# Rework of the kernel's opening: PE warm-up matmuls, one-pass v/sv projection over all eight PSUM banks, reordered w_in units, and the LRU rate on GpSimd

A Trainium2 kernel in Tile, reviewed for correctness before it was run.

## The reference

~~~python
import jax, jax.numpy as jnp
from jax import lax
import numpy as np
D_MODEL = 1024
BATCH = 1
SEQ = 512
DEPTH = 1
N_BRANCH = 4
BRANCH_W = D_MODEL // N_BRANCH
N_GROUPS = 4
GROUP_W = BRANCH_W // N_GROUPS
SHORTCONV_K = 3
GLA_CHUNK = 64
GLA_RANK = 16
GLA_TAU = 16.0
SGU_CHUNK = 128
LRU_CONV_K = 4
LRU_C = 8.0
N_MEM = 256
XA_HEADS = 4
XA_HEAD_DIM = D_MODEL // XA_HEADS
D_FF = ((8 * D_MODEL // 3 + 127) // 128) * 128
FFN_CONV_K = 3
N_NORMS = 7
EPS = 1e-6
IN_WIDTHS = (BRANCH_W, BRANCH_W, BRANCH_W,
             BRANCH_W, BRANCH_W, BRANCH_W, BRANCH_W, GLA_RANK,
             BRANCH_W, BRANCH_W,
             BRANCH_W, BRANCH_W)
D_IN = sum(IN_WIDTHS)
SPLIT_POINTS = tuple(int(v) for v in np.cumsum(IN_WIDTHS)[:-1])
kernel_name = 'hybrid_gated_parallel_mixer_trunk'
def rms_norm(x, g):
    xf = x.astype(jnp.float32)
    y = xf * lax.rsqrt(jnp.mean(xf * xf, axis=-1, keepdims=True) + EPS)
    return (y * g.astype(jnp.float32)).astype(x.dtype)
def layer_norm(x, g, b):
    xf = x.astype(jnp.float32)
    mu = jnp.mean(xf, axis=-1, keepdims=True)
    var = jnp.mean(jnp.square(xf - mu), axis=-1, keepdims=True)
    y = (xf - mu) * lax.rsqrt(var + EPS) * g.astype(jnp.float32) + b.astype(jnp.float32)
    return y.astype(x.dtype)
def causal_dwconv(x, w, b=None):
    k = w.shape[0]
    y = lax.conv_general_dilated(
        x, w[:, None, :].astype(x.dtype), window_strides=(1,), padding=[(k - 1, 0)],
        dimension_numbers=('NWC', 'WIO', 'NWC'), feature_group_count=x.shape[-1])
    if b is not None:
        y = y + b.astype(x.dtype)
    return y
def shortconv_branch(bg, cg, xin, conv_w):
    return bg * causal_dwconv(cg * xin, conv_w)
def gla_branch(q, k, v, r, a_lr, w_alpha, b_alpha, norm_g):
    bsz, s, _ = q.shape
    n = s // GLA_CHUNK
    def heads(t):
        return t.astype(jnp.float32).reshape(bsz, n, GLA_CHUNK, N_GROUPS, GROUP_W)
    qh = heads(q) * (GROUP_W ** -0.5)
    kh, vh = heads(k), heads(v)
    glog = jax.nn.log_sigmoid((a_lr @ w_alpha + b_alpha).astype(jnp.float32)) / GLA_TAU
    gcum = jnp.cumsum(heads(glog), axis=2)
    g_last = gcum[:, :, -1]
    q_dec = qh * jnp.exp(gcum)
    k_dec = kh * jnp.exp(-gcum)
    causal = jnp.tril(jnp.ones((GLA_CHUNK, GLA_CHUNK), dtype=bool))
    scores = jnp.where(causal, jnp.einsum('bnihd,bnjhd->bnhij', q_dec, k_dec), 0.0)
    o_intra = jnp.einsum('bnhij,bnjhv->bnihv', scores, vh)
    k_to_end = kh * jnp.exp(g_last[:, :, None] - gcum)
    kv = jnp.einsum('bnjhd,bnjhv->bnhdv', k_to_end, vh)
    def step(state, inp):
        decay, kv_n = inp
        return jnp.exp(decay)[..., None] * state + kv_n, state
    init = jnp.zeros((bsz, N_GROUPS, GROUP_W, GROUP_W), jnp.float32)
    _, s_prev = lax.scan(step, init, (jnp.moveaxis(g_last, 1, 0), jnp.moveaxis(kv, 1, 0)))
    s_prev = jnp.moveaxis(s_prev, 0, 1)
    o = o_intra + jnp.einsum('bnihd,bnhdv->bnihv', q_dec, s_prev)
    o = o * lax.rsqrt(jnp.mean(o * o, axis=-1, keepdims=True) + EPS)
    o = o.reshape(bsz, s, BRANCH_W) * norm_g.astype(jnp.float32)
    return o.astype(q.dtype) * jax.nn.silu(r)
def sgu_branch(u, v, ln_g, ln_b, w_s, b_s):
    bsz, s, _ = v.shape
    n = s // SGU_CHUNK
    vn = layer_norm(v, ln_g, ln_b).reshape(bsz, n, SGU_CHUNK, N_GROUPS, GROUP_W)
    mask = jnp.tril(jnp.ones((SGU_CHUNK, SGU_CHUNK), dtype=w_s.dtype))
    mixed = jnp.einsum('gij,bnjgc->bnigc', w_s * mask, vn) + b_s.T[:, :, None]
    return u * mixed.reshape(bsz, s, BRANCH_W)
def rglru_branch(xr, gate, conv_w, conv_b, w_a, b_a, w_x, b_x, lam):
    bsz, s, _ = xr.shape
    xc = causal_dwconv(xr, conv_w, conv_b)
    xg = xc.reshape(bsz, s, N_GROUPS, GROUP_W)
    r = jax.nn.sigmoid(jnp.einsum('bsgi,gio->bsgo', xg, w_a).reshape(bsz, s, BRANCH_W) + b_a)
    i = jax.nn.sigmoid(jnp.einsum('bsgi,gio->bsgo', xg, w_x).reshape(bsz, s, BRANCH_W) + b_x)
    log_a = -LRU_C * r.astype(jnp.float32) * jax.nn.softplus(-lam.astype(jnp.float32))
    a = jnp.exp(log_a)
    mult = jnp.sqrt(-jnp.expm1(2.0 * log_a))
    bx = mult * (i * xc).astype(jnp.float32)
    def combine(lft, rgt):
        a1, b1 = lft
        a2, b2 = rgt
        return a1 * a2, a2 * b1 + b2
    _, h = lax.associative_scan(combine, (a, bx), axis=1)
    return h.astype(xr.dtype) * jax.nn.gelu(gate)
def hybrid_mixer(h, w_in, sc_conv_w, gla_w_alpha, gla_b_alpha, gla_norm_g,
                 sgu_ln_g, sgu_ln_b, sgu_w, sgu_b,
                 lru_conv_w, lru_conv_b, lru_w_a, lru_b_a, lru_w_x, lru_b_x, lru_lambda,
                 w_gate, b_gate, w_branch, w_mix_out):
    bsz, s, _ = h.shape
    proj = h @ w_in
    (a_b, a_c, a_x, q, k, v, r, a_lr, su, sv, rx, rg) = jnp.split(proj, SPLIT_POINTS, axis=-1)
    ya = shortconv_branch(a_b, a_c, a_x, sc_conv_w)
    yb = gla_branch(q, k, v, r, a_lr, gla_w_alpha, gla_b_alpha, gla_norm_g)
    yc = sgu_branch(su, sv, sgu_ln_g, sgu_ln_b, sgu_w, sgu_b)
    yd = rglru_branch(rx, rg, lru_conv_w, lru_conv_b, lru_w_a, lru_b_a, lru_w_x, lru_b_x, lru_lambda)
    y_stack = jnp.stack([ya, yb, yc, yd], axis=2)
    branch = jnp.einsum('bskc,kcd->bskd', y_stack, w_branch)
    gates = jax.nn.sigmoid((h @ w_gate).reshape(bsz, s, N_BRANCH, D_MODEL) + b_gate)
    merged = jnp.sum(gates * branch, axis=2)
    return merged @ w_mix_out
def cross_attention(h, mem_n, wq, wkv, wo):
    bsz, s, _ = h.shape
    m = mem_n.shape[1]
    q = (h @ wq).reshape(bsz, s, XA_HEADS, XA_HEAD_DIM)
    k, v = jnp.split(mem_n @ wkv, 2, axis=-1)
    k = k.reshape(bsz, m, XA_HEADS, XA_HEAD_DIM)
    v = v.reshape(bsz, m, XA_HEADS, XA_HEAD_DIM)
    sc = jnp.einsum('bshd,bmhd->bhsm', q, k).astype(jnp.float32) * (XA_HEAD_DIM ** -0.5)
    p = jax.nn.softmax(sc, axis=-1).astype(v.dtype)
    o = jnp.einsum('bhsm,bmhd->bshd', p, v).reshape(bsz, s, D_MODEL)
    return o @ wo
def conv_ffn(h, w_up, conv_w, conv_b, w_down):
    up = causal_dwconv(h @ w_up, conv_w, conv_b)
    g, val = jnp.split(up, 2, axis=-1)
    return (jax.nn.gelu(g) * val) @ w_down
def setup_inputs(seed: int = 0) -> dict:
    key = jax.random.key(seed)
    ks = iter(jax.random.split(key, 40))
    L, D, W, G, C = DEPTH, D_MODEL, BRANCH_W, N_GROUPS, GROUP_W
    def nrm(shape, scale):
        return jax.random.normal(next(ks), shape, jnp.float32) * scale
    def gain(shape):
        return 1.0 + nrm(shape, 0.05)
    a8 = jax.random.uniform(next(ks), (L, W), jnp.float32, 0.9, 0.999)
    a_base = a8 ** (1.0 / LRU_C)
    lru_lambda = jnp.log(a_base) - jnp.log1p(-a_base)
    return {
        'x': nrm((BATCH, SEQ, D), 1.0),
        'mem': nrm((BATCH, N_MEM, D), 1.0),
        'norm_g': gain((L, N_NORMS, D)),
        'w_in': nrm((L, D, D_IN), D ** -0.5),
        'sc_conv_w': nrm((L, SHORTCONV_K, W), SHORTCONV_K ** -0.5),
        'gla_w_alpha': nrm((L, GLA_RANK, W), GLA_RANK ** -0.5),
        'gla_b_alpha': nrm((L, W), 0.5),
        'gla_norm_g': gain((L, W)),
        'sgu_ln_g': gain((L, W)),
        'sgu_ln_b': nrm((L, W), 0.02),
        'sgu_w': nrm((L, G, SGU_CHUNK, SGU_CHUNK), SGU_CHUNK ** -0.5),
        'sgu_b': 1.0 + nrm((L, G, SGU_CHUNK), 0.1),
        'lru_conv_w': nrm((L, LRU_CONV_K, W), LRU_CONV_K ** -0.5),
        'lru_conv_b': nrm((L, W), 0.02),
        'lru_w_a': nrm((L, G, C, C), C ** -0.5),
        'lru_b_a': nrm((L, W), 0.1),
        'lru_w_x': nrm((L, G, C, C), C ** -0.5),
        'lru_b_x': nrm((L, W), 0.1),
        'lru_lambda': lru_lambda,
        'w_gate': nrm((L, D, N_BRANCH * D), D ** -0.5),
        'b_gate': nrm((L, N_BRANCH, D), 0.1),
        'w_branch': nrm((L, N_BRANCH, W, D), W ** -0.5),
        'w_mix_out': nrm((L, D, D), D ** -0.5),
        'xa_wq': nrm((L, D, D), D ** -0.5),
        'xa_wkv': nrm((L, D, 2 * D), D ** -0.5),
        'xa_wo': nrm((L, D, D), D ** -0.5),
        'ffn_w_up': nrm((L, D, 2 * D_FF), D ** -0.5),
        'ffn_conv_w': nrm((L, FFN_CONV_K, 2 * D_FF), FFN_CONV_K ** -0.5),
        'ffn_conv_b': nrm((L, 2 * D_FF), 0.02),
        'ffn_w_down': nrm((L, D_FF, D), D_FF ** -0.5),
    }
def reference(x, mem, norm_g, w_in, sc_conv_w, gla_w_alpha, gla_b_alpha, gla_norm_g,
              sgu_ln_g, sgu_ln_b, sgu_w, sgu_b,
              lru_conv_w, lru_conv_b, lru_w_a, lru_b_a, lru_w_x, lru_b_x, lru_lambda,
              w_gate, b_gate, w_branch, w_mix_out, xa_wq, xa_wkv, xa_wo,
              ffn_w_up, ffn_conv_w, ffn_conv_b, ffn_w_down):
    for l in range(DEPTH):
        g = norm_g[l]
        h = rms_norm(x, g[0])
        y = hybrid_mixer(h, w_in[l], sc_conv_w[l], gla_w_alpha[l], gla_b_alpha[l], gla_norm_g[l],
                         sgu_ln_g[l], sgu_ln_b[l], sgu_w[l], sgu_b[l],
                         lru_conv_w[l], lru_conv_b[l], lru_w_a[l], lru_b_a[l], lru_w_x[l], lru_b_x[l],
                         lru_lambda[l], w_gate[l], b_gate[l], w_branch[l], w_mix_out[l])
        x = x + rms_norm(y, g[1])
        h = rms_norm(x, g[2])
        mem_n = rms_norm(mem, g[4])
        y = cross_attention(h, mem_n, xa_wq[l], xa_wkv[l], xa_wo[l])
        x = x + rms_norm(y, g[3])
        h = rms_norm(x, g[5])
        y = conv_ffn(h, ffn_w_up[l], ffn_conv_w[l], ffn_conv_b[l], ffn_w_down[l])
        x = x + rms_norm(y, g[6])
    return x
_drawn_inputs = setup_inputs
def setup_inputs(seed=0):
    import zlib
    import numpy as np
    out = dict(_drawn_inputs(seed))
    spreads = {}
    factors = {'gla_norm_g': 4.345,
     'sgu_ln_g': 3.545,
     'sgu_ln_b': 8.0,
     'lru_b_a': 8.0,
     'lru_b_x': 8.0,
     'ffn_conv_b': 4.104}
    for name, (base, spread) in spreads.items():
        noise = np.random.default_rng([zlib.crc32(name.encode()), seed]).standard_normal(out[name].shape)
        drawn = base * np.exp(spread * noise) if base else spread * noise
        out[name] = __import__('jax').numpy.asarray(drawn.astype(out[name].dtype))
    for name, factor in factors.items():
        out[name] = (out[name] * factor).astype(out[name].dtype)
    return out
~~~

## The kernel before

This version passed the check below.

Parts that the change does not touch are left out, as marked.

~~~python
from contextlib import ExitStack
import concourse.bass as bass
import concourse.tile as tile
from concourse import mybir
from concourse.masks import make_identity
from concourse._compat import with_exitstack
F32 = mybir.dt.float32
F32R = mybir.dt.float32r
I32 = mybir.dt.int32
AF = mybir.ActivationFunctionType
ALU = mybir.AluOpType
AX = mybir.AxisListType
PSUM = bass.MemoryType.PSUM
P = 128
S = 512
D = 1024
KT = D // P
FF = 2816
NF = FF // P
NMEM = 256
EPS = 1e-6
NSLOT = 76
LOOK = 2
_PAR = {}
_off = 0
for _n, _w in (("norm", 7 * KT), ("scw", 6), ("balpha", 2), ("glang", 2), ("lcw", 8), ("lcb", 2),
               ("lba", 2), ("lbx", 2), ("bgate", 32), ("fcw", 3 * 2 * NF), ("fcb", 2 * NF)):
    _PAR[_n] = _off
    _off += _w
NPAR = _off
@with_exitstack
def tile_trunk(ctx: ExitStack, tc: tile.TileContext, a: dict, out: bass.AP):
    nc = tc.nc
    cp = ctx.enter_context(tc.tile_pool(name="cp", bufs=1))
    sp = ctx.enter_context(tc.tile_pool(name="sp", bufs=1))
    wp = ctx.enter_context(tc.tile_pool(name="wp", bufs=1))
    tp = ctx.enter_context(tc.tile_pool(name="tp", bufs=2))
    pp = ctx.enter_context(tc.tile_pool(name="pp", bufs=1, space=PSUM))
    scalar, vector, gpsimd, tensor, sync = nc.scalar, nc.vector, nc.gpsimd, nc.tensor, nc.sync
    free = list(range(NSLOT))
    held = {}
    serial = [0]
    def get(name, dt=F32):
        i = free.pop(0)
        serial[0] += 1
        t = sp.tile([P, S], dt, tag=f"s{i}", name=f"{name}_{serial[0]}")
        held[id(t)] = (i, t)
        return t
    def put(*ts):
        for t in ts:
            free.append(held.pop(id(t))[0])
    def bank(tag, name):
        serial[0] += 1
        return pp.tile([P, S], F32, tag=tag, bufs={"A": 2, "B": 4, "C": 2}[tag], name=f"{name}_{serial[0]}")
    def load_unit(ap, n):
        serial[0] += 1
        raw = wp.tile([P, 1024], F32, tag="raw", bufs=4, name=f"raw_{serial[0]}")
        hi = wp.tile([P, 1024], F32R, tag="whi", bufs=4, name=f"whi_{serial[0]}")
        lo = wp.tile([P, 1024], F32R, tag="wlo", bufs=4, name=f"wlo_{serial[0]}")
        sync.dma_start(raw[:, :n], ap)
        scalar.copy(hi[:, :n], raw[:, :n])
        vector.tensor_tensor(lo[:, :n], raw[:, :n], hi[:, :n].bitcast(F32), op=ALU.subtract)
        return lambda c0, c1: (hi[:, c0:c1], lo[:, c0:c1])
    js = (0, NF, 1, NF + 1)
    order = (2, 3, 0, 1)
    plan = [(a["w_in"][i], 1024) for i in range(18)]
    for kb in order:
        for m in range(KT):
            plan += [(a["w_br"][kb * 2 + m // 4], 1024)] if m % 4 == 0 else []
            plan += [(a["w_gate"][kb * KT + m], 1024)]
    for nm in ("w_mix", "w_k", "w_v", "w_q"):
        plan += [(a[nm][m], 1024) for m in range(KT)]
    plan += [(a["w_o"][m], 1024) for m in range(4)]
    plan += [(a["w_up"][j], 1024) for j in js[:3]]
    for f in range(2, NF):
        plan += [(a["w_up"][f], 1024), (a["w_up"][NF + f], 1024)]
    NP = NF // 2
# ... lines 78 to 80 left out
    def prefetch(n):
        while len(loaded) < min(taken[0] + n, len(plan)):
            loaded.append(load_unit(*plan[len(loaded)]))
    def unit(ahead=LOOK):
        prefetch(1 + ahead)
        taken[0] += 1
        return loaded[taken[0] - 1]
    def unit_kept(ap, n=1024):
        serial[0] += 1
        raw = wp.tile([P, 1024], F32, tag="raw", bufs=4, name=f"raw_{serial[0]}")
        sync.dma_start(raw[:, :n], ap)
        ts = []
        for c in range(0, n, S):
            e = min(S, n - c)
            hi, lo = get("kwh", F32R), get("kwl", F32R)
            scalar.copy(hi[:, :e], raw[:, c:c + e])
            vector.tensor_tensor(lo[:, :e], raw[:, c:c + e], hi[:, :e].bitcast(F32), op=ALU.subtract)
            ts.append((hi, lo))
        def cols(c0, c1):
            hi, lo = ts[c0 // S]
            return hi[:, c0 % S:c0 % S + c1 - c0], lo[:, c0 % S:c0 % S + c1 - c0]
        return cols, [t for p in ts for t in p]
    def mm3(ps, w, x, first, last):
        tensor.matmul(ps, lhsT=w[0], rhs=x[0], start=first, stop=False)
        tensor.matmul(ps, lhsT=w[0], rhs=x[1], start=False, stop=False)
        tensor.matmul(ps, lhsT=w[1], rhs=x[0], start=False, stop=last)
    fibers = []
    def pump():
        if fibers:
            try:
                next(fibers[0])
            except StopIteration:
                fibers.pop(0)
    def drain():
        while fibers:
            pump()
    def dense(ps, wu, xs, width=P, base=0, first=True, last=True, tok=None):
        tok = slice(0, xs[0][0].shape[1]) if tok is None else tok
        n = len(xs)
        for k, (xh, xl) in enumerate(xs):
            c = base + k * width
            mm3(ps, wu(c, c + width), (xh[:, tok], xl[:, tok]), first and k == 0, last and k == n - 1)
            pump()
    def split(src, name, free_src=False):
        hi, lo = get(name + "h", F32R), get(name + "l", F32R)
        scalar.copy(hi, src)
        vector.tensor_tensor(lo, src, hi.bitcast(F32), op=ALU.subtract)
        if free_src:
            put(src)
        return hi, lo
    par = cp.tile([P, NPAR], F32, name="par")
    def pc(name, i):
        o = _PAR[name] + i
        return par[:, o:o + 1]
    def gcol(n, k):
        return pc("norm", n * KT + k)
    ident = cp.tile([P, P], F32, name="ident")
    make_identity(nc, ident)
    ones = cp.tile([P, 1], F32, name="ones")
    gpsimd.memset(ones, 1.0)
    epsc = cp.tile([P, 1], F32, name="epsc")
    gpsimd.memset(epsc, EPS)
    warm = tp.tile([P, 1], F32, tag="warm", bufs=1, name="warm")
    scalar.activation(warm, ones, AF.Sqrt)
    halfones = cp.tile([P, 2], F32, name="halfones")
    gpsimd.memset(halfones, 0.0)
    gpsimd.memset(halfones[0:64, 0:1], 1.0)
    gpsimd.memset(halfones[64:128, 1:2], 1.0)
    def rstd_tok(parts, name, red=None, width=D, t0=0, t1=4):
        red = ones if red is None else red
        w = red.shape[1]
        ps = bank("C", "sumtok")
        for t in range(t0, t1):
            for j, sq in enumerate(parts):
                tensor.matmul(ps[:, t * w:(t + 1) * w], lhsT=sq[:, t * P:(t + 1) * P], rhs=red,
                              start=j == 0, stop=j == len(parts) - 1)
        return rstd_of(ps, slice(t0 * w, t1 * w), name, width)
    def rstd_of(src, c, name, width=D):
        serial[0] += 1
        rs = tp.tile([P, 8], F32, tag="rs", bufs=4, name=f"{name}_{serial[0]}")
        scalar.activation(rs[:, c], src[:, c], AF.Sqrt, bias=epsc, scale=1.0 / width)
        vector.reciprocal(rs[:, c], rs[:, c])
        return rs
    class RowNorm:
        def __init__(self, src, n, name):
            self.src, self.n, self.name, self.todo = src, n, name, [(t, c) for t in range(n) for c in range(2)]
            self.parts = tp.tile([P, 2, 4], F32, tag="parts", bufs=2, name=f"{name}_parts")
        def step(self, count):
            for _ in range(count):
                t, c = self.todo.pop(0)
                row = get("row")
                sync.dma_start(row, self.src[t][:, c * S:(c + 1) * S])
                scalar.activation(row, row, AF.Square, accum_out=self.parts[:, c, t:t + 1])
                put(row)
        def rstd(self):
            self.step(len(self.todo))
            vector.tensor_add(self.parts[:, 0, 0:self.n], self.parts[:, 0, 0:self.n], self.parts[:, 1, 0:self.n])
            return rstd_of(self.parts[:, 0, :], slice(0, self.n), self.name)
    def bcast_tok(rs, w=1, t0=0, t1=4):
        ps = bank("C", "bctok")
        for t in range(t0, t1):
            for j in range(w):
                r = P // w
                tensor.matmul(ps[j * r:(j + 1) * r, t * P:(t + 1) * P],
                              lhsT=rs[:, t * w + j:t * w + j + 1].to_broadcast([P, r]), rhs=ident,
                              start=True, stop=True)
        return ps
    x = [get(f"x{k}") for k in range(KT)]
    VA = 256 + 16
    vps = [bank("B", f"va{t}") for t in range(4)]
    sps = [bank("A", f"sv{t}") for t in range(2)]
    gn0 = cp.tile([P, KT], F32, name="gn0")
    scalar.dma_start(gn0, a["par"][:, 0:KT])
    xg, svw = [], []
    xnorm = RowNorm(a["x_rows"], 4, "rs0")
    def rows(ps, k, wpair, tiles):
        for i, (xi, wi) in enumerate(((0, 0), (1, 0), (0, 1))):
            for bk, t in zip(ps, tiles):
                tensor.matmul(bk[:, 0:wpair[wi].shape[1]], lhsT=xg[k][xi][:, t * P:(t + 1) * P], rhs=wpair[wi],
                              start=k == 0 and i == 0, stop=k == KT - 1 and i == 2)
    for k in range(KT):
        sync.dma_start(x[k], a["xT"][k])
        raw = wp.tile([P, 1024], F32, tag="raw", bufs=4, name=f"rawv{k}")
        if k == 0:
            sync.dma_start(raw[:, 0:VA], a["w_vs"][k][:, 0:VA])
            sync.dma_start(raw[:, VA:VA + 256], a["w_vs"][k][:, VA:VA + 256])
        else:
            sync.dma_start(raw[:, 0:VA + 256], a["w_vs"][k])
        if k == 4:
            sync.dma_start(par, a["par"])
        hi, lo = get("xgh", F32R), get("xgl", F32R)
        scalar.activation(hi, x[k], AF.Copy, scale=gn0[:, k:k + 1])
        wh = wp.tile([P, 1024], F32R, tag="whi", bufs=4, name=f"whv{k}")
        wl = wp.tile([P, 1024], F32R, tag="wlo", bufs=4, name=f"wlv{k}")
        if k == 0:
            vector.tensor_copy(wh[:, 0:VA], raw[:, 0:VA])
        else:
            scalar.copy(wh[:, 0:VA], raw[:, 0:VA])
        vector.scalar_tensor_tensor(lo, x[k], gn0[:, k:k + 1], hi.bitcast(F32), op0=ALU.mult, op1=ALU.subtract)
        vector.tensor_tensor(wl[:, 0:VA], raw[:, 0:VA], wh[:, 0:VA].bitcast(F32), op=ALU.subtract)
        xg.append((hi, lo))
        if k % 2 == 0:
            svw.append((get("svwh", F32R), get("svwl", F32R)))
        c = slice((k % 2) * 256, (k % 2 + 1) * 256)
        sh, sl = svw[-1][0][:, c], svw[-1][1][:, c]
        scalar.copy(sh, raw[:, VA:VA + 256])
        vector.tensor_tensor(sl, raw[:, VA:VA + 256], sh.bitcast(F32), op=ALU.subtract)
        rows(vps, k, (wh[:, 0:VA], wl[:, 0:VA]), range(4))
        rows(sps, k, (sh, sl), (0, 1))
        xnorm.step((0, 0, 1, 1, 1, 1, 2, 2)[k])
    with tc.high_priority():
        rs0 = xnorm.rstd()
        rb0 = bcast_tok(rs0)
        rb0s = get("rb0s")
        scalar.copy(rb0s, rb0)
    prefetch(3)
    vt = [get("vt") for _ in range(2)]
    svt = [get("svt") for _ in range(2)]
    altok = tp.tile([P, 64], F32, tag="altok", bufs=1, name="altok")
    alps = bank("C", "alT")
    for t in range(2):
        c = slice((t % 2) * 256, (t % 2 + 1) * 256)
        scalar.activation(svt[0][:, c], sps[t][:, 0:256], AF.Copy, scale=rs0[:, t:t + 1])
    for t in range(4):
        scalar.activation(altok[:, t * 16:(t + 1) * 16], vps[t][:, 256:VA], AF.Copy, scale=rs0[:, t:t + 1])
    for t in range(4):
        c = slice((t % 2) * 256, (t % 2 + 1) * 256)
        scalar.activation(vt[t // 2][:, c], vps[t][:, 0:256], AF.Copy, scale=rs0[:, t:t + 1])
    for t in (2, 3):
        ps = bank("A", f"sv{t}")
        for k in range(KT):
            c = slice((k % 2) * 256, (k % 2 + 1) * 256)
            rows([ps], k, (svw[k // 2][0][:, c], svw[k // 2][1][:, c]), (t,))
        c = slice((t % 2) * 256, (t % 2 + 1) * 256)
        scalar.activation(svt[1][:, c], ps[:, 0:256], AF.Copy, scale=rs0[:, t:t + 1])
        if t == 2:
            for i in range(4):
                tensor.transpose(alps[0:16, i * P:(i + 1) * P], altok[:, i * 16:(i + 1) * 16], ident)
            alr = get("alr")
            vector.tensor_copy(alr[0:16, :], alps[0:16, :])
    for pair in svw:
        put(*pair)
    put(*x)
    def vtok(t, c0, c1):
        return vt[t // 2][:, (t % 2) * 256 + c0:(t % 2) * 256 + c1]
    lngb = get("lngb")
    sync.dma_start(lngb[:, 0:256], a["ln_g"].partition_broadcast(P))
    sync.dma_start(lngb[:, 256:512], a["ln_b"].partition_broadcast(P))
    sguw = get("sguw")
    sync.dma_start(sguw, a["sgu_wT"])
    gpsimd.affine_select(out=sguw.rearrange("p (g i) -> p g i", g=4), in_=sguw.rearrange("p (g i) -> p g i", g=4),
                         pattern=[[0, 4], [1, P]], compare_op=ALU.is_ge, fill=0.0, base=0, channel_multiplier=-1)
    sgub = get("sgub")
    for j in range(2):
        sync.dma_start(sgub[j * 64:(j + 1) * 64, 0:256].rearrange("p (g i) -> p g i", g=2),
                         a["sgu_b"][j::2].partition_broadcast(64))
    lruw = get("lruw")
    gpsimd.memset(lruw, 0.0)
    for wi, wn in enumerate(("lru_w_a", "lru_w_x")):
        for j in range(2):
            r = slice(j * 64, (j + 1) * 64)
            dst = lruw[r, wi * 256:(wi + 1) * 256].rearrange("p (g c) -> p g c", g=2)[:, :, j * 64:(j + 1) * 64]
            sync.dma_start(dst, a[wn][j::2].rearrange("g i o -> i g o"))
    walpha = cp.tile([16, 256], F32, name="walpha")
    gpsimd.dma_start(walpha, a["w_alpha"])
    scanm = get("scanm")
    gpsimd.memset(scanm, 1.0)
    gpsimd.memset(scanm.rearrange("p (n i) -> p n i", i=64)[:, :, 0:1], 0.0)
    causal = cp.tile([P, P], F32, name="causal")
    gpsimd.memset(causal, 0.0)
    for j in range(2):
        blk = causal[j * 64:(j + 1) * 64, j * 64:(j + 1) * 64]
        gpsimd.memset(blk, 1.0)
        gpsimd.affine_select(out=blk, in_=blk, pattern=[[1, 64]], compare_op=ALU.is_ge, fill=0.0, base=0,
                             channel_multiplier=-1)
    y = [[None] * 2 for _ in range(4)]
    R2 = range(2)
    def w_in(tag="A"):
        ps = bank(tag, "win")
        dense(ps, unit(), xg)
        return ps
    def normed(ps, name):
        t = get(name)
        vector.tensor_tensor(t, ps, rb0s, op=ALU.mult)
        return t
    mixed = []
    def sgu_fiber():
        vn = []
        for t in range(4):
            if t % 2 == 0:
                vnt = get("vn")
                vn.append(vnt)
            c = slice((t % 2) * 256, (t % 2 + 1) * 256)
            sv = svt[t // 2][:, c]
            st6 = tp.tile([P, 6], F32, tag="st6", name=f"st6_{t}")
            vector.bn_stats(st6, sv)
            mv = tp.tile([P, 2], F32, tag="mv", name=f"mv_{t}")
            vector.bn_aggr(mv, st6)
            sd = tp.tile([P, 1], F32, tag="sd", name=f"sd_{t}")
            scalar.activation(sd, mv[:, 1:2], AF.Sqrt, bias=epsc)
            vector.reciprocal(sd, sd)
            vector.tensor_scalar(vnt[:, c], sv, mv[:, 0:1], sd, op0=ALU.subtract, op1=ALU.mult)
            vector.tensor_mul(vnt[:, c], vnt[:, c], lngb[:, 0:256])
            vector.tensor_add(vnt[:, c], vnt[:, c], lngb[:, 256:512])
            yield
        put(*svt, lngb)
        for _ in range(3):
            yield
        mxs = [bank("C", "mx") for _ in R2]
        for p in R2:
            for t in range(4):
                for j in R2:
                    g = 2 * p + j
                    tensor.matmul(mxs[p][j * 64:(j + 1) * 64, t * P:(t + 1) * P],
                                  lhsT=vn[t // 2][:, (t % 2) * 256 + g * 64:(t % 2) * 256 + (g + 1) * 64],
                                  rhs=sguw[:, g * P:(g + 1) * P], start=True, stop=True)
        yield
        for p in R2:
            mx = mxs[p]
            yc = get("yc")
            vector.tensor_tensor(yc.rearrange("p (n i) -> p n i", n=4), mx.rearrange("p (n i) -> p n i", n=4),
                                 sgub[:, p * P:(p + 1) * P].unsqueeze(1).to_broadcast([P, 4, P]), op=ALU.add)
            vector.tensor_mul(yc, yc, rb0s)
            mixed.append(yc)
# ... lines 345 to 348 left out
    gl_dl = [tp.tile([P, 8], F32, tag="dl", name=f"dl{p}") for p in R2]
    gl_r = []
    def decay_fiber():
# ... lines 352 to 358 left out
        ee = wp.tile([P, 1024], F32, tag="raw", bufs=4, name="ee")
# ... lines 360 to 377 left out
    def gla_fiber(p):
# ... lines 379 to 384 left out
        for t in range(4):
            tt = slice(t * P, (t + 1) * P)
            for hh in R2:
                f = slice(hh * 64, hh * 64 + 64)
                tensor.matmul(sps2[hh][:, tt], lhsT=gl_k[p][f, tt], rhs=gl_q[p][f, tt], start=True, stop=True)
        yield
        st = []
        for hh in R2:
            sm = get("st")
            gpsimd.memset(sm, 0.0)
            vector.copy_predicated(sm.rearrange("p (n i) -> p n i", n=4),
                                   causal.bitcast(I32).unsqueeze(1).to_broadcast([P, 4, P]),
                                   sps2[hh].rearrange("p (n i) -> p n i", n=4))
            st.append(sm)
        ss = [get("ss") for _ in R2]
        for t in ss:
            gpsimd.memset(t, 0.0)
        for _ in range(3):
            yield
        kv = [bank("B", "kv0"), bank("B", "kv1")]
        for n in range(7):
            r = slice((n % 2) * 64, (n % 2) * 64 + 64)
            c = slice((n // 2) * P, (n // 2 + 1) * P)
            tensor.matmul(kv[n % 2][:, c], lhsT=ktt[r, c], rhs=vtok(n // 2, p * P, (p + 1) * P)[r, :],
                          start=True, stop=True)
        yield
        for n in range(7):
            for hh in R2:
                f = slice(hh * 64, hh * 64 + 64)
                def at(m):
                    return ss[m // 4][f, (m % 4) * P + hh * 64:(m % 4) * P + hh * 64 + 64]
                src = kv[n % 2][f, (n // 2) * P + hh * 64:(n // 2) * P + hh * 64 + 64]
                if n == 0:
                    vector.tensor_copy(at(1), src)
                else:
                    vector.scalar_tensor_tensor(at(n + 1), at(n), gl_dl[p][f, n:n + 1], src,
                                                op0=ALU.mult, op1=ALU.add)
            yield
        o_ps = bank("B", "o")
        for t in range(4):
            tt = slice(t * P, (t + 1) * P)
            for hh in R2:
                f = slice(hh * 64, hh * 64 + 64)
                tensor.matmul(o_ps[f, tt], lhsT=vtok(t, p * P + hh * 64, p * P + hh * 64 + 64),
                              rhs=st[hh][:, tt], start=t == 0, stop=False, skip_group_check=True)
        for _ in range(6):
            yield
        for n in range(1, 8):
            tensor.matmul(o_ps[:, n * 64:(n + 1) * 64], lhsT=ss[n // 4][:, (n % 4) * P:(n % 4 + 1) * P],
                          rhs=gl_q[p][:, n * 64:(n + 1) * 64], start=False, stop=n == 7, skip_group_check=True)
        yield
        sq = get("sq")
# ... lines 437 to 439 left out
        for t in range(4):
            tensor.matmul(ps[:, 2 * t:2 * t + 2], lhsT=sq[:, t * P:(t + 1) * P], rhs=halfones, start=True, stop=True)
        rs = tp.tile([P, 8], F32, tag="rsg", name=f"rsg{p}")
        scalar.activation(rs, ps[:, 0:8], AF.Sqrt, bias=epsc, scale=1.0 / 64.0)
        vector.reciprocal(rs, rs)
        rw = get("rw")
# ... lines 446 to 449 left out
        for t in range(4):
            tt = slice(t * P, (t + 1) * P)
            tensor.matmul(rb[:, tt], lhsT=rw[:, tt], rhs=ident, start=True, stop=True)
        yield
        scalar.copy(sq, rb)
        vector.scalar_tensor_tensor(sq, o_ps, pc("glang", p), sq, op0=ALU.mult, op1=ALU.mult)
        put(*st, ktt, *ss, rw, gl_q[p], gl_k[p], gl_kte[p])
        while len(gl_r) <= p:
            yield
        vector.tensor_mul(sq, sq, gl_r[p])
        put(gl_r[p])
        y[1][p] = split(sq, "yb", True)
    lam = cp.tile([P, 2], F32, name="lam")
    la = [tp.tile([P, 2], F32, tag=f"la{i}", bufs=1, name=f"la{i}") for i in range(5)]
    pos8, neg8 = la[3], la[4]
    def lru_rate():
        sync.dma_start(lam, a["lam"])
        scalar.activation(la[0], lam, AF.Abs)
        scalar.activation(la[0], la[0], AF.Exp, scale=-1.0)
        vector.tensor_scalar(la[1], la[0], 2.0, None, op0=ALU.add)
        vector.reciprocal(la[1], la[1])
        vector.tensor_mul(la[0], la[0], la[1])
        vector.tensor_mul(la[1], la[0], la[0])
        vector.tensor_scalar(la[2], la[1], 1.0 / 17.0, 1.0 / 15.0, op0=ALU.mult, op1=ALU.add)
        for c in (13.0, 11.0, 9.0, 7.0, 5.0, 3.0, 1.0):
            vector.tensor_mul(la[2], la[2], la[1])
            vector.tensor_scalar(la[2], la[2], 1.0 / c, None, op0=ALU.add)
        vector.tensor_mul(la[2], la[2], la[0])
        vector.tensor_scalar(la[1], lam, -1.0, 0.0, op0=ALU.mult, op1=ALU.max)
        vector.scalar_tensor_tensor(la[1], la[2], 2.0, la[1], op0=ALU.mult, op1=ALU.add)
        vector.tensor_scalar(pos8, la[1], 8.0, None, op0=ALU.mult)
        vector.tensor_scalar(neg8, la[1], -8.0, None, op0=ALU.mult)
    def conv(dst, src, taps, wname, stride, off, bias):
        scalar.activation(dst, src, AF.Identity, bias=bias, scale=pc(wname, (taps - 1) * stride + off))
        for s in range(1, taps):
            vector.scalar_tensor_tensor(dst[:, s:S], src[:, 0:S - s], pc(wname, (taps - 1 - s) * stride + off),
                                        dst[:, s:S], op0=ALU.mult, op1=ALU.add)
    lru_h, lru_g = [None] * 2, []
    def lru_fiber(p, rx):
        xc = get("xc")
        conv(xc, rx, 4, "lcw", 2, p, pc("lcb", p))
        yield
        gr, gi = bank("C", "gr"), bank("C", "gi")
        for i, ps in enumerate((gr, gi)):
            for t in R2:
                tt = slice(t * 256, (t + 1) * 256)
                tensor.matmul(ps[:, tt], lhsT=lruw[:, i * 256 + p * P:i * 256 + (p + 1) * P], rhs=xc[:, tt],
                              start=True, stop=True)
        yield
        rr, ii = rx, get("ii")
        scalar.activation(rr, gr, AF.Sigmoid, bias=pc("lba", p))
        scalar.activation(ii, gi, AF.Sigmoid, bias=pc("lbx", p))
        vector.tensor_mul(xc, xc, ii)
        av = get("av")
        scalar.activation(av, rr, AF.Exp, scale=neg8[:, p:p + 1])
        scalar.activation(rr, rr, AF.Tanh, scale=pos8[:, p:p + 1])
        vector.tensor_mul(ii, av, av)
        vector.scalar_tensor_tensor(ii, ii, 1.0, rr, op0=ALU.add, op1=ALU.mult)
        scalar.activation(ii, ii, AF.Sqrt)
        vector.tensor_mul(xc, xc, ii)
        vector.tensor_tensor_scan(rr, av, xc, 0.0, op0=ALU.mult, op1=ALU.add)
        put(xc, ii, av)
        while len(lru_g) <= p:
            yield
        gg = lru_g[p]
        vector.tensor_mul(gg, gg, rr)
        put(rr)
        y[3][p] = split(gg, "yd", True)
    fibers += [decay_fiber(), sgu_fiber()]
    for p in R2:
        kr = normed(w_in("AB"[p]), "kr")
        vector.tensor_mul(gl_kte[p], kr, gl_kte[p])
        vector.tensor_mul(gl_k[p], kr, gl_k[p])
        put(kr)
    drain()
    lru_rate()
    for p in R2:
        ps = w_in("B")
        vector.scalar_tensor_tensor(gl_q[p], ps, 0.125, gl_q[p], op0=ALU.mult, op1=ALU.mult)
    for p in R2:
        rx = normed(w_in(), "rx")
        fibers.append(lru_fiber(p, rx))
        if p == 0:
            fibers.append(gla_fiber(0))
    fibers.append(gla_fiber(1))
    for p in R2:
        ps = w_in()
        vector.tensor_tensor(mixed[p], ps, mixed[p], op=ALU.mult)
        y[2][p] = split(mixed[p], "yc", True)
    for p in R2:
        gg = normed(w_in(), "gg")
        scalar.activation(gg, gg, AF.Gelu_apprx_tanh)
        lru_g.append(gg)
    sc = [normed(w_in(), "ac") for _ in R2]
    for p in R2:
        vector.tensor_mul(sc[p], sc[p], rb0s)
        ps = w_in()
        vector.tensor_tensor(sc[p], ps, sc[p], op=ALU.mult)
        cv = get("cv")
        conv(cv, sc[p], 3, "scw", 2, p, 0.0)
        vector.tensor_mul(cv, cv, rb0s)
        put(sc[p])
        sc[p] = cv
    for p in R2:
        ps = w_in()
        vector.tensor_tensor(sc[p], ps, sc[p], op=ALU.mult)
        y[0][p] = split(sc[p], "ya", True)
    for p in R2:
        r = normed(w_in(), "r")
        sg = get("sg")
        scalar.activation(sg, r, AF.Sigmoid)
        vector.tensor_mul(sg, sg, r)
        put(r)
        gl_r.append(sg)
    acc = [None] * KT
    merged = []
    for ki, kb in enumerate(order):
        for m in range(KT):
            if m % 4 == 0:
                wb = unit()
            wg = unit()
            gp = bank("A", "gate")
            dense(gp, wg, xg)
            if kb == 1:
                drain()
            bp = bank("C", "br")
            dense(bp, wb, y[kb], base=(m % 4) * 256)
            sg = normed(gp, "sg")
            scalar.activation(sg, sg, AF.Sigmoid, bias=pc("bgate", kb * KT + m))
            vector.tensor_tensor(sg, bp, sg, op=ALU.mult)
            if ki == 0:
                acc[m] = sg
            else:
                vector.tensor_add(acc[m], acc[m], sg)
                put(sg)
                if ki == 3:
                    merged.append(split(acc[m], "mg", True))
        for p in range(2):
            put(*y[kb][p])
    for t in xg:
        put(*t)
    put(rb0s, lruw, *vt)
    mm = [get("mem") for _ in range(4)]
    for j in range(4):
        sync.dma_start(mm[j], a["memT"][j])
    rsm = RowNorm(a["mem_rows"], 2, "rsm").rstd()
    rbm = bcast_tok(rsm, t1=2)
    mem = []
    for j in range(4):
        for i in range(2):
            c = slice(i * 256, (i + 1) * 256)
            vector.scalar_tensor_tensor(mm[j][:, c], mm[j][:, c], gcol(4, 2 * j + i), rbm[:, 0:256],
                                        op0=ALU.mult, op1=ALU.mult)
        mem.append(split(mm[j], "mem", True))
    memk = [(mem[k // 2][0][:, (k % 2) * 256:(k % 2 + 1) * 256],
             mem[k // 2][1][:, (k % 2) * 256:(k % 2 + 1) * 256]) for k in range(KT)]
    LO, HI = slice(0, 256), slice(256, S)
    HALF = (slice(0, S), slice(S, D))
    T4 = range(4)
    def gains(n):
        g2 = [get("gain") for _ in range(2)]
        for c in range(2):
            sync.dma_start(g2[c], a["g_rows"][n, HALF[c]].partition_broadcast(P))
        return g2
    class TokNorm:
        def __init__(self, name):
            self.ss = tp.tile([P, 8], F32, tag="tss", bufs=6, name=f"ss_{name}")
            self.rs = tp.tile([P, 4], F32, tag="trs", bufs=6, name=f"rs_{name}")
        def square(self, src, t, c):
            sq = get("sq")
            scalar.activation(sq, src, AF.Square, accum_out=self.ss[:, c * 4 + t:c * 4 + t + 1])
            put(sq)
        def add(self, t0, t1):
            vector.tensor_add(self.rs[:, t0:t1], self.ss[:, t0:t1], self.ss[:, 4 + t0:4 + t1])
        def root(self, t0, t1):
            r = self.rs[:, t0:t1]
            scalar.activation(r, r, AF.Sqrt, bias=epsc, scale=1.0 / D)
            vector.reciprocal(r, r)
        def col(self, t):
# ... lines 629 to 637 left out
    for t in T4:
        for c in range(2):
            sync.dma_start(xt[t][c], a["x_rows"][t][:, HALF[c]])
    g1 = gains(1)
    n1, n2 = TokNorm("n1"), TokNorm("n2")
# ... lines 643 to 665 left out
    qs = cp.tile([P, 8], F32, name="qs")
# ... lines 667 to 717 left out
    def scores(hd, q):
        pr = [get("p"), get("p")]
        for t2 in range(2):
# ... lines 721 to 729 left out
            mx = tp.tile([P, 4], F32, tag="mx", bufs=4, name=f"mx_{serial[0]}")
# ... lines 731 to 854 left out
    def gate_up(cg, cv):
        scalar.activation(cg, cg, AF.Gelu_apprx_tanh)
        vector.tensor_mul(cg, cg, cv)
        put(cv)
        return split(cg, "g", True)
    ups = [bank("B", "up") for _ in js]
    for tok in (LO, HI):
        for k in range(KT):
            if tok == LO and k == KT - 2:
                turn3(2)
            for i in range(4):
                mm3(ups[i][:, tok], upw[i](k * P, (k + 1) * P), (h3[k][0][:, tok], h3[k][1][:, tok]),
                    k == 0, k == KT - 1)
    put(*upk[1])
    prefetch(3)
    g = [None] * NF
    for f in range(2, NF):
        cg = up(f)
# ... lines 873 to 882 left out
    def down_post(ps, t, c):
        n5.square(ps, t, c)
        if c == 1:
            n5.add(t, t + 1)
        yt[t][c] = get("yt")
        vector.tensor_tensor(yt[t][c], ps, g6[c], op=ALU.mult)
    def finish(t):
        n5.root(t, t + 1)
        for c in range(2):
            vector.scalar_tensor_tensor(yt[t][c], yt[t][c], n5.col(t), xt[t][c], op0=ALU.mult, op1=ALU.add)
            sync.dma_start(out[t][:, HALF[c]], yt[t][c])
        put(*yt[t])
    ps = [bank("B", "dn") for _ in range(4)]
    for fp in range(NP):
        tok_unit(ps, g, T4, fp, unit())
    for t in range(4):
        down_post(ps[t], t, 0)
        if t == 0:
            scalar.activation(warm, n5.ss[:, 0:1], AF.Sqrt, scale=0.0, bias=epsc)
    for ts, tag in (((0, 1), "A"), ((2, 3), "C")):
        ps = {t: bank(tag, "dn") for t in ts}
        wus = []
        for fp in range(NP):
            wus.append(unit(3 if fp < NP - 2 else 2))
            if fp < NP - 2:
                tok_unit(ps, g, ts, fp, wus[-1])
# ... lines 909 to 913 left out
def _layout(inp):
    import numpy as np
    i = {k: np.asarray(v) for k, v in inp.items()}
    def mt(w, width=P):
        k, m = w.shape
        return np.ascontiguousarray(
            w.reshape(k // P, P, m // width, width).transpose(2, 1, 0, 3).reshape(m // width, P, (k // P) * width))
    def cols(v):
        v = v.reshape(-1, v.shape[-1])
        return v.reshape(v.shape[0], -1, P).transpose(2, 0, 1).reshape(P, -1)
    d = {}
    d["xT"] = np.ascontiguousarray(i["x"][0].T).reshape(KT, P, S)
    d["memT"] = np.ascontiguousarray(
        i["mem"][0].T.reshape(4, 2, P, NMEM).transpose(0, 2, 1, 3)).reshape(4, P, 2 * NMEM)
    w = i["w_in"][0]
    names = ("ab", "ac", "ax", "q", "k", "v", "r", "alr", "su", "sv", "rx", "rg")
    widths = (256,) * 7 + (16,) + (256,) * 4
    seg, o = {}, 0
    for n, wd in zip(names, widths):
        seg[n] = w[:, o:o + wd]
        o += wd
    d["w_in"] = mt(np.concatenate([seg[n] for n in ("k", "q", "rx", "su", "rg", "ac", "ax", "ab", "r")], axis=1))
    d["x_rows"] = i["x"][0].reshape(4, P, D)
    d["mem_rows"] = i["mem"][0].reshape(2, P, D)
    def moving(w):
        k, m = w.shape
        return np.ascontiguousarray(
            w.reshape(k // 256, 2, P, m // S, S).transpose(3, 0, 2, 1, 4).reshape(-1, P, 2 * S))
    d["w_vs"] = np.concatenate([seg["v"], seg["alr"], seg["sv"]], axis=1).reshape(KT, P, 528)
    d["par"] = np.ascontiguousarray(np.concatenate([
        cols(i["norm_g"][0]), cols(i["sc_conv_w"][0]), cols(i["gla_b_alpha"]), cols(i["gla_norm_g"]),
        cols(i["lru_conv_w"][0]), cols(i["lru_conv_b"]), cols(i["lru_b_a"]), cols(i["lru_b_x"]),
        cols(i["b_gate"][0]), cols(i["ffn_conv_w"][0]), cols(i["ffn_conv_b"])], axis=1))
    d["lam"] = np.ascontiguousarray(cols(i["lru_lambda"]))
    d["ln_g"] = i["sgu_ln_g"][0]
    d["ln_b"] = i["sgu_ln_b"][0]
    d["sgu_wT"] = np.ascontiguousarray(i["sgu_w"][0].transpose(2, 0, 1)).reshape(P, S)
    d["sgu_b"] = i["sgu_b"][0]
    d["lru_w_a"] = i["lru_w_a"][0]
    d["lru_w_x"] = i["lru_w_x"][0]
    d["w_alpha"] = i["gla_w_alpha"][0]
    d["w_gate"] = mt(i["w_gate"][0])
    d["w_br"] = np.ascontiguousarray(
        i["w_branch"][0].reshape(4, 2, P, 2, 4, P).transpose(0, 3, 2, 4, 1, 5)).reshape(8, P, 1024)
    d["w_mix"] = moving(i["w_mix_out"][0])
    d["w_q"] = mt(i["xa_wq"][0])
    d["w_k"] = mt(i["xa_wkv"][0][:, :D])
    d["w_v"] = moving(i["xa_wkv"][0][:, D:])
    d["w_o"] = moving(i["xa_wo"][0])
    d["w_up"] = mt(i["ffn_w_up"][0])
    d["w_down"] = moving(i["ffn_w_down"][0])
    d["g_rows"] = i["norm_g"][0]
    return {k: np.ascontiguousarray(v) for k, v in d.items()}
def kernel(**inputs):
    import numpy as _np
# ... lines 969 to 974 left out
    for name, v in _layout(inputs).items():
        arrays[f"in_{name}"] = v
        args[name] = nc.dram_tensor(f"in_{name}", v.shape, _mybir.dt.from_np(v.dtype), kind="ExternalInput").ap()
    out = nc.dram_tensor("out_y", (S // P, P, D), F32, kind="ExternalOutput").ap()
# ... lines 979 to 983 left out
~~~

## The change

The change shortens the start of the kernel. Dummy matmuls keep the PE busy while the first DMAs land, the first weight tile and norm gain arrive in one small DMA, and all four token tiles of v, alpha and sv accumulate in a single pass over the eight k tiles. The `rg` and `r` projections move to the front, so the decay and SGU fibers run under them and the later LRU and GLA fibers never wait for their gates. The tiny softplus series for the LRU rate moves from VectorE to GpSimd.

~~~diff
--- before.py
+++ after.py
@@ -19,8 +19,9 @@
 NF = FF // P
 NMEM = 256
 EPS = 1e-6
 NSLOT = 76
+SPIN = 6
 LOOK = 2
 _PAR = {}
 _off = 0
 for _n, _w in (("norm", 7 * KT), ("scw", 6), ("balpha", 2), ("glang", 2), ("lcw", 8), ("lcb", 2),
@@ -133,8 +134,14 @@
         o = _PAR[name] + i
         return par[:, o:o + 1]
     def gcol(n, k):
         return pc("norm", n * KT + k)
+    idle = bank("C", "idle")
+    spin = get("spin", F32R)
+    vector.memset(spin.bitcast(F32), 1.0)
+    for _ in range(SPIN):
+        tensor.matmul(idle, lhsT=spin[:, 0:P], rhs=spin, start=True, stop=True)
+    put(spin)
     ident = cp.tile([P, P], F32, name="ident")
     make_identity(nc, ident)
     ones = cp.tile([P, 1], F32, name="ones")
     gpsimd.memset(ones, 1.0)
@@ -187,48 +194,53 @@
         return ps
     x = [get(f"x{k}") for k in range(KT)]
     VA = 256 + 16
     vps = [bank("B", f"va{t}") for t in range(4)]
-    sps = [bank("A", f"sv{t}") for t in range(2)]
-    gn0 = cp.tile([P, KT], F32, name="gn0")
-    scalar.dma_start(gn0, a["par"][:, 0:KT])
-    xg, svw = [], []
+    sps = [bank("CCAA"[t], f"sv{t}") for t in range(4)]
+    wg0 = cp.tile([P, VA + KT], F32, name="wg0")
+    gn0 = wg0[:, VA:VA + KT]
+    scalar.dma_start(wg0, a["w_vg"])
+    xg = []
     xnorm = RowNorm(a["x_rows"], 4, "rs0")
-    def rows(ps, k, wpair, tiles):
+    VS = VA + 256
+    def rows(ps, k, wpair):
         for i, (xi, wi) in enumerate(((0, 0), (1, 0), (0, 1))):
-            for bk, t in zip(ps, tiles):
-                tensor.matmul(bk[:, 0:wpair[wi].shape[1]], lhsT=xg[k][xi][:, t * P:(t + 1) * P], rhs=wpair[wi],
+            for t in range(4):
+                tensor.matmul(ps[t][:, 0:wpair[wi].shape[1]], lhsT=xg[k][xi][:, t * P:(t + 1) * P], rhs=wpair[wi],
                               start=k == 0 and i == 0, stop=k == KT - 1 and i == 2)
     for k in range(KT):
-        sync.dma_start(x[k], a["xT"][k])
         raw = wp.tile([P, 1024], F32, tag="raw", bufs=4, name=f"rawv{k}")
+        cuts = (slice(0, 256), slice(256, S)) if k == 0 else (slice(0, S),)
+        for c in cuts:
+            sync.dma_start(x[k][:, c], a["xT"][k][:, c])
         if k == 0:
-            sync.dma_start(raw[:, 0:VA], a["w_vs"][k][:, 0:VA])
-            sync.dma_start(raw[:, VA:VA + 256], a["w_vs"][k][:, VA:VA + 256])
+            sync.dma_start(raw[:, VA:VS], a["w_vs"][k][:, VA:VS])
         else:
-            sync.dma_start(raw[:, 0:VA + 256], a["w_vs"][k])
+            sync.dma_start(raw[:, 0:VS], a["w_vs"][k])
         if k == 4:
             sync.dma_start(par, a["par"])
         hi, lo = get("xgh", F32R), get("xgl", F32R)
-        scalar.activation(hi, x[k], AF.Copy, scale=gn0[:, k:k + 1])
+        for c in cuts:
+            scalar.activation(hi[:, c], x[k][:, c], AF.Copy, scale=gn0[:, k:k + 1])
         wh = wp.tile([P, 1024], F32R, tag="whi", bufs=4, name=f"whv{k}")
         wl = wp.tile([P, 1024], F32R, tag="wlo", bufs=4, name=f"wlv{k}")
         if k == 0:
-            vector.tensor_copy(wh[:, 0:VA], raw[:, 0:VA])
+            vector.tensor_copy(wh[:, 0:VA], wg0[:, 0:VA])
+            scalar.copy(wh[:, VA:VS], raw[:, VA:VS])
         else:
-            scalar.copy(wh[:, 0:VA], raw[:, 0:VA])
+            scalar.copy(wh[:, 0:VS], raw[:, 0:VS])
         vector.scalar_tensor_tensor(lo, x[k], gn0[:, k:k + 1], hi.bitcast(F32), op0=ALU.mult, op1=ALU.subtract)
-        vector.tensor_tensor(wl[:, 0:VA], raw[:, 0:VA], wh[:, 0:VA].bitcast(F32), op=ALU.subtract)
+        for c, src in (((0, VA), wg0), ((VA, VS), raw)) if k == 0 else (((0, VS), raw),):
+            vector.tensor_tensor(wl[:, c[0]:c[1]], src[:, c[0]:c[1]], wh[:, c[0]:c[1]].bitcast(F32), op=ALU.subtract)
         xg.append((hi, lo))
-        if k % 2 == 0:
-            svw.append((get("svwh", F32R), get("svwl", F32R)))
-        c = slice((k % 2) * 256, (k % 2 + 1) * 256)
-        sh, sl = svw[-1][0][:, c], svw[-1][1][:, c]
-        scalar.copy(sh, raw[:, VA:VA + 256])
-        vector.tensor_tensor(sl, raw[:, VA:VA + 256], sh.bitcast(F32), op=ALU.subtract)
-        rows(vps, k, (wh[:, 0:VA], wl[:, 0:VA]), range(4))
-        rows(sps, k, (sh, sl), (0, 1))
-        xnorm.step((0, 0, 1, 1, 1, 1, 2, 2)[k])
+        va, sv = (wh[:, 0:VA], wl[:, 0:VA]), (wh[:, VA:VS], wl[:, VA:VS])
+        if k < KT - 1:
+            rows(vps, k, va)
+            rows(sps, k, sv)
+        else:
+            rows(sps, k, sv)
+            rows(vps, k, va)
+    xnorm.step(8)
     with tc.high_priority():
         rs0 = xnorm.rstd()
         rb0 = bcast_tok(rs0)
         rb0s = get("rb0s")
@@ -236,31 +248,21 @@
     prefetch(3)
     vt = [get("vt") for _ in range(2)]
     svt = [get("svt") for _ in range(2)]
     altok = tp.tile([P, 64], F32, tag="altok", bufs=1, name="altok")
-    alps = bank("C", "alT")
-    for t in range(2):
+    for t in range(4):
         c = slice((t % 2) * 256, (t % 2 + 1) * 256)
-        scalar.activation(svt[0][:, c], sps[t][:, 0:256], AF.Copy, scale=rs0[:, t:t + 1])
+        scalar.activation(svt[t // 2][:, c], sps[t][:, 0:256], AF.Copy, scale=rs0[:, t:t + 1])
     for t in range(4):
         scalar.activation(altok[:, t * 16:(t + 1) * 16], vps[t][:, 256:VA], AF.Copy, scale=rs0[:, t:t + 1])
     for t in range(4):
         c = slice((t % 2) * 256, (t % 2 + 1) * 256)
         scalar.activation(vt[t // 2][:, c], vps[t][:, 0:256], AF.Copy, scale=rs0[:, t:t + 1])
-    for t in (2, 3):
-        ps = bank("A", f"sv{t}")
-        for k in range(KT):
-            c = slice((k % 2) * 256, (k % 2 + 1) * 256)
-            rows([ps], k, (svw[k // 2][0][:, c], svw[k // 2][1][:, c]), (t,))
-        c = slice((t % 2) * 256, (t % 2 + 1) * 256)
-        scalar.activation(svt[1][:, c], ps[:, 0:256], AF.Copy, scale=rs0[:, t:t + 1])
-        if t == 2:
-            for i in range(4):
-                tensor.transpose(alps[0:16, i * P:(i + 1) * P], altok[:, i * 16:(i + 1) * 16], ident)
-            alr = get("alr")
-            vector.tensor_copy(alr[0:16, :], alps[0:16, :])
-    for pair in svw:
-        put(*pair)
+    alps = bank("C", "alT")
+    for i in range(4):
+        tensor.transpose(alps[0:16, i * P:(i + 1) * P], altok[:, i * 16:(i + 1) * 16], ident)
+    alr = get("alr")
+    vector.tensor_copy(alr[0:16, :], alps[0:16, :])
     put(*x)
     def vtok(t, c0, c1):
         return vt[t // 2][:, (t % 2) * 256 + c0:(t % 2) * 256 + c1]
     lngb = get("lngb")
@@ -465,21 +467,22 @@
     def lru_rate():
         sync.dma_start(lam, a["lam"])
         scalar.activation(la[0], lam, AF.Abs)
         scalar.activation(la[0], la[0], AF.Exp, scale=-1.0)
-        vector.tensor_scalar(la[1], la[0], 2.0, None, op0=ALU.add)
+        gpsimd.tensor_scalar(la[1], la[0], 2.0, None, op0=ALU.add)
         vector.reciprocal(la[1], la[1])
-        vector.tensor_mul(la[0], la[0], la[1])
-        vector.tensor_mul(la[1], la[0], la[0])
-        vector.tensor_scalar(la[2], la[1], 1.0 / 17.0, 1.0 / 15.0, op0=ALU.mult, op1=ALU.add)
+        gpsimd.tensor_mul(la[0], la[0], la[1])
+        gpsimd.tensor_mul(la[1], la[0], la[0])
+        gpsimd.tensor_scalar(la[2], la[1], 1.0 / 17.0, 1.0 / 15.0, op0=ALU.mult, op1=ALU.add)
         for c in (13.0, 11.0, 9.0, 7.0, 5.0, 3.0, 1.0):
-            vector.tensor_mul(la[2], la[2], la[1])
-            vector.tensor_scalar(la[2], la[2], 1.0 / c, None, op0=ALU.add)
-        vector.tensor_mul(la[2], la[2], la[0])
-        vector.tensor_scalar(la[1], lam, -1.0, 0.0, op0=ALU.mult, op1=ALU.max)
-        vector.scalar_tensor_tensor(la[1], la[2], 2.0, la[1], op0=ALU.mult, op1=ALU.add)
-        vector.tensor_scalar(pos8, la[1], 8.0, None, op0=ALU.mult)
-        vector.tensor_scalar(neg8, la[1], -8.0, None, op0=ALU.mult)
+            gpsimd.tensor_mul(la[2], la[2], la[1])
+            gpsimd.tensor_scalar(la[2], la[2], 1.0 / c, None, op0=ALU.add)
+        gpsimd.tensor_mul(la[2], la[2], la[0])
+        gpsimd.tensor_scalar(la[1], lam, -1.0, 0.0, op0=ALU.mult, op1=ALU.max)
+        gpsimd.tensor_scalar(la[2], la[2], 2.0, None, op0=ALU.mult)
+        gpsimd.tensor_add(la[1], la[1], la[2])
+        gpsimd.tensor_scalar(pos8, la[1], 8.0, None, op0=ALU.mult)
+        gpsimd.tensor_scalar(neg8, la[1], -8.0, None, op0=ALU.mult)
     def conv(dst, src, taps, wname, stride, off, bias):
         scalar.activation(dst, src, AF.Identity, bias=bias, scale=pc(wname, (taps - 1) * stride + off))
         for s in range(1, taps):
             vector.scalar_tensor_tensor(dst[:, s:S], src[:, 0:S - s], pc(wname, (taps - 1 - s) * stride + off),
@@ -516,16 +519,27 @@
         put(rr)
         y[3][p] = split(gg, "yd", True)
     fibers += [decay_fiber(), sgu_fiber()]
     for p in R2:
+        gg = normed(w_in("AB"[p]), "gg")
+        scalar.activation(gg, gg, AF.Gelu_apprx_tanh)
+        lru_g.append(gg)
+    for p in R2:
+        r = normed(w_in("AB"[p]), "r")
+        sg = get("sg")
+        scalar.activation(sg, r, AF.Sigmoid)
+        vector.tensor_mul(sg, sg, r)
+        put(r)
+        gl_r.append(sg)
+    drain()
+    lru_rate()
+    for p in R2:
         kr = normed(w_in("AB"[p]), "kr")
         vector.tensor_mul(gl_kte[p], kr, gl_kte[p])
         vector.tensor_mul(gl_k[p], kr, gl_k[p])
         put(kr)
-    drain()
-    lru_rate()
     for p in R2:
-        ps = w_in("B")
+        ps = w_in("AB"[p])
         vector.scalar_tensor_tensor(gl_q[p], ps, 0.125, gl_q[p], op0=ALU.mult, op1=ALU.mult)
     for p in R2:
         rx = normed(w_in(), "rx")
         fibers.append(lru_fiber(p, rx))
@@ -535,12 +549,8 @@
     for p in R2:
         ps = w_in()
         vector.tensor_tensor(mixed[p], ps, mixed[p], op=ALU.mult)
         y[2][p] = split(mixed[p], "yc", True)
-    for p in R2:
-        gg = normed(w_in(), "gg")
-        scalar.activation(gg, gg, AF.Gelu_apprx_tanh)
-        lru_g.append(gg)
     sc = [normed(w_in(), "ac") for _ in R2]
     for p in R2:
         vector.tensor_mul(sc[p], sc[p], rb0s)
         ps = w_in()
@@ -553,15 +563,8 @@
     for p in R2:
         ps = w_in()
         vector.tensor_tensor(sc[p], ps, sc[p], op=ALU.mult)
         y[0][p] = split(sc[p], "ya", True)
-    for p in R2:
-        r = normed(w_in(), "r")
-        sg = get("sg")
-        scalar.activation(sg, r, AF.Sigmoid)
-        vector.tensor_mul(sg, sg, r)
-        put(r)
-        gl_r.append(sg)
     acc = [None] * KT
     merged = []
     for ki, kb in enumerate(order):
         for m in range(KT):
@@ -931,16 +934,17 @@
     seg, o = {}, 0
     for n, wd in zip(names, widths):
         seg[n] = w[:, o:o + wd]
         o += wd
-    d["w_in"] = mt(np.concatenate([seg[n] for n in ("k", "q", "rx", "su", "rg", "ac", "ax", "ab", "r")], axis=1))
+    d["w_in"] = mt(np.concatenate([seg[n] for n in ("rg", "r", "k", "q", "rx", "su", "ac", "ax", "ab")], axis=1))
     d["x_rows"] = i["x"][0].reshape(4, P, D)
     d["mem_rows"] = i["mem"][0].reshape(2, P, D)
     def moving(w):
         k, m = w.shape
         return np.ascontiguousarray(
             w.reshape(k // 256, 2, P, m // S, S).transpose(3, 0, 2, 1, 4).reshape(-1, P, 2 * S))
     d["w_vs"] = np.concatenate([seg["v"], seg["alr"], seg["sv"]], axis=1).reshape(KT, P, 528)
+    d["w_vg"] = np.concatenate([d["w_vs"][0][:, 0:272], cols(i["norm_g"][0])[:, 0:KT]], axis=1)
     d["par"] = np.ascontiguousarray(np.concatenate([
         cols(i["norm_g"][0]), cols(i["sc_conv_w"][0]), cols(i["gla_b_alpha"]), cols(i["gla_norm_g"]),
         cols(i["lru_conv_w"][0]), cols(i["lru_conv_b"]), cols(i["lru_b_a"]), cols(i["lru_b_x"]),
         cols(i["b_gate"][0]), cols(i["ffn_conv_w"][0]), cols(i["ffn_conv_b"])], axis=1))
~~~

## The check

The check is the build for the chip, then a run in the instruction-level simulator with its race detector on. The run must end, and the outputs must be finite and agree with the reference within bounds. The ways it can end:

A. it passes
B. a data race: two accesses to the same memory (SBUF, PSUM or DRAM) that nothing orders, a PSUM bank conflict among them
C. a semaphore race: a wait that different increments can meet, or an increment or clear that is not ordered with a wait and can change what the wait sees
D. deadlock or hang: instructions wait on each other for ever, whether the build finds the cycle, the simulator stops, or the run times out
E. NaN or inf turns up in an output or on the way
F. wrong values: finite, but they differ from the reference by more than the check allows
G. a read of memory that was never written or still holds another tile's data, or an access out of bounds
H. the build refuses the kernel: no space, an operand or instruction that the hardware rules do not allow, or a check of the builder such as low-precision accumulation
I. the chip stops the program with an error

## The review, before the run

**Warm-up operand (least trusted).** `vector.memset(spin.bitcast(F32), 1.0)` writes a tile that `tensor.matmul(idle, lhsT=spin[:, 0:P], rhs=spin, ...)` reads as F32R. Every other F32R operand here is written by an instruction whose output is itself F32R, such as `scalar.copy(hi, src)`. A build rule that wants rounded producers would refuse this one. The value 1.0 is exact in either format, so numerics are safe. Shapes match `dense`: 128 stationary columns, 512 moving, one bank.

**PSUM banks.** A has 2, B has 4, C has 2.
- `idle` takes a C bank, is never read, and is released after six closed matmuls.
- The loop then holds `vps` in 4 B, and `sps` from `"CCAA"[t]` in 2 C and 2 A: all eight banks.
- `bctok` is a third C tile, written in code order before `sv0` and `sv1` are read, so a slot cycle was considered. A C slot needs `scalar.activation(svt[t // 2][:, c], sps[t][:, 0:256], ...)`. That needs the finished matmuls, `rs0` and a fresh `svt` slot, and nothing from `rb0`.
- The high-priority `scalar.copy(rb0s, rb0)` is not ready until `bctok` is written, so ScalarE can take the `svt` copies first. `alT` follows `bctok` in tag order, and `bctok` needs nothing from it. No cycle.

**Accumulation groups.** In `rows`, `start=k == 0 and i == 0` fires once per bank and `stop=k == KT - 1 and i == 2` once. Each bank holds one group. Swapping the sv and va order at the last k is harmless.

**First-tile inputs.** At k=0 only `raw[:, VA:VS]` is loaded. `wh[:, 0:VA]` and `wl[:, 0:VA]` come from `wg0`, and the split loop pairs `(0, VA)` with `wg0`. Nothing reads `raw[:, 0:VA]` there. `w_vg` is [128, 272+8]. `cols(norm_g[0])[:, 0:KT]` is row 0, so `gn0` sees the old values. Both halves of `x[0]` and `hi` are written before `lo` reads them.

**SBUF space.** `sp` is 76 × 2 KiB and `wp` is 12 × 4 KiB, 200 KiB together against about 208 KiB usable (the Trainium skill's SBUF page). `wg0` replaces 32 bytes with 1120. The visible `cp` and `tp` tiles come to about 5 KiB before the change, so this fits unless omitted tiles are large.

**Slots.** `spin` is put after its last use, and the eight `svw` slots lose both `get` and `put`. Holding two `gg` and two `sg` earlier leaves the early phase far below 76. All reuse follows `put` in code order.

**Weight order.** `_layout` gives rg, r, k, q, rx, su, ac, ax, ab. The trunk consumes gg, r, kr, q, rx, mixed, ac, ax, ab, two units each: 18, as in `plan`.

**Fibers.** The gg and r units supply 32 pumps, and by the `drain()` after them decay and SGU are finished. `gl_k` and `gl_kte` are therefore complete before the `kr` products. `lru_rate()` precedes every `lru_fiber`. `lru_g` and `gl_r` are full before any wait such as `while len(gl_r) <= p`, so no fiber spins. Earlier completion lowers pressure in the gate phase.

**Row norm.** `xnorm.step(8)` consumes all eight entries, and `rstd` steps zero more. The squares still write distinct columns of `parts`.

**LRU rate on GpSimd.** All operands are SBUF [128, 2]. The fused `2*la[2] + la[1]` becomes a multiply and an add, and `la[1]` is overwritten only after the series is done with it. The formula is unchanged. The Pool reads after writes stay on the same partitions, and Tile supplies the waits.

**Races.** No manual semaphores or critical sections are added, and every access goes through tracked tiles.

The F32R producer is the one doubt no visible line closes. The existing `hi.bitcast(F32)` uses show only that reading such a view works.

A 66%, B 2%, C 1%, D 7%, E 1%, F 3%, G 2%, H 17%, I 1%.

Forecast: A

## The result

The version passed the check. It also gave the right result on a Trainium2 chip.

## Which parts matter

Each of these was run through the same check:

- the change without its part at lines 23 to 137 (from `LOOK = 2`) of the kernel before: passed the check

## Why

The version passed the check and gave the right result on a chip. It also passed without its warm-up part. The rest is a reading of why each risky place holds.

**Warm-up operand.** The tile comes from `get("spin", F32R)` and is written through a view, `vector.memset(spin.bitcast(F32), 1.0)`. `tensor.matmul(idle, lhsT=spin[:, 0:P], rhs=spin, start=True, stop=True)` then reads it as F32R. The pass shows that the build accepts this writer here. Nothing reads `idle`, so its contents cannot reach an output, and the run without this part fits that. The same pattern with a value that needs rounding was not run.

**Bank C.** This is the place where the change creates a new wait. Tag C has two slots. `idle` uses one and is finished after six matmuls. `sv0` and `sv1` then hold both C slots through the k loop.

In code order, the next first write to tag C is the matmul in `rb0 = bcast_tok(rs0)`. The reads that free a slot, `scalar.activation(svt[t // 2][:, c], sps[t][:, 0:256], AF.Copy, scale=rs0[:, t:t + 1])`, come after it. So the waiter stands before the release.

No cycle closes because those reads need only the finished `sps` matmuls, `rs0` and a slot for `svt`. `rs0` comes from `xnorm.rstd()`, which uses row DMAs, ScalarE and VectorE and no PSUM. `scalar.copy(rb0s, rb0)` is earlier in the code, but it is not ready while `rb0` is unwritten, and other ready work may go ahead of it. Had the `svt` copies used `rb0s` instead of `rs0`, each side would have needed the other.

**One pass over the weights.** `whi` and `wlo` rotate over four slots. The old code kept sv weights in `svw` because token tiles 2 and 3 came in a second pass. Now all eight banks accumulate in the same trip that writes `wh` and `wl`, so no later pass needs a rotated tile. Removing `svw` while a second pass after the loop still read `wh` and `wl` would have kept the first four tiles of each tag held while the fifth waited for a slot.

**First tile.** At k = 0 columns 0 to 271 come from `wg0`, and `raw` holds only `VA:VS`. Both the `wh` writes and the `wl` loop split there. Using the single `(0, VS)` range on `raw` would have read 272 columns that no DMA filled.

**Accumulation.** In `rows`, `start` is true once and `stop` once per bank: 8 trips of 3 matmuls give 24 per bank. Each bank carries one group, so swapping sv and va in the last trip changes no sum.

**Order of units.** The layout list `"rg", "r", "k", "q", "rx", "su", "ac", "ax", "ab"` matches the consumption order, two units each, 18 in all. Moving the code without the list would have multiplied by the wrong weights, probably with finite results.

**Fibers.** The first four units pump 32 times, and by the `drain()` after them decay and SGU are complete, before `vector.tensor_mul(gl_kte[p], kr, gl_kte[p])`. `lru_g` and `gl_r` are filled before the LRU and GLA fibers start, so the `while` loops shown in them do not wait.

**GpSimd series.** All operands are [128, 2] in SBUF, and each instruction reads the partitions it writes. The GpSimd hazard in the Trainium skill's GPSIMD Engine Reference concerns partitions that a different core wrote. `vector.reciprocal` in the middle is an ordinary tracked cross-engine dependency. Splitting the fused multiply-add leaves the formula unchanged.

The runs do not isolate the bank change, the unit order or the GpSimd move. They also do not show whether the warm-up saves time.

## On a chip

The check's race detector looks for PSUM bank conflicts, which the Trainium skill's PSUM page describes as a hardware error with wrong data; a simulator pass still leaves open the chip's own timing between engines. Here the chip run gave the right result. Whether six warm-up matmuls release the PE clock gate is shown by no run.

## The review in hindsight

The review was right. The deciding step was the bank count: it noticed that `bctok` is a third C tile, "written in code order before `sv0` and `sv1` are read", and closed the suspicion by listing what the `svt` copies need: finished matmuls, `rs0` and a slot. A need for `rb0s` there would have made a cycle, and the line shows `scale=rs0[:, t:t + 1]` instead.

It put its largest doubt, 17% on H, on the F32R tile written through a bitcast, and said that no visible line closed it. The pass settled that the build takes it. The doubt stayed below the forecast, and a constant 1.0 in an unread product could not put wrong values in an output.

One weak spot: "far below 76" for the SBUF slots was asserted without a count. The early release of `spin` and the removal of the eight `svw` slots support it, but no peak was worked out.

## What to carry to other kernels

When a rewrite fills every PSUM bank at once, find the next tile of each tag and list what the reads that free its slot depend on. For a release that stands later in the code, check that it needs nothing that comes from the waiting tile, directly or through other tiles and slots. When work is moved earlier, check that the packed weight order moved with it and that everything the fibers fill is drained before its first use. A result that nothing reads can still fail at the build, so check its operands' dtypes and slots too.
